# A change to a kernel

A Trainium2 kernel in Tile. Each change is traced through the code before it is run; then its result is given, and at the end why.

## The inputs

From the reference program:

~~~python
D_MODEL = 1024
BATCH = 1
SEQ = 512
DEPTH = 1
N_MEM = 256
EPS = 1e-6
MLSTM_HEADS = 4
MLSTM_HEAD_DIM = D_MODEL // MLSTM_HEADS
MLSTM_DIM = MLSTM_HEADS * MLSTM_HEAD_DIM
MLSTM_CHUNK = 128
CONV_WIDTH = 4
SGU_GROUPS = 8
SGU_GROUP_DIM = D_MODEL // SGU_GROUPS
SGU_DIM = SGU_GROUPS * SGU_GROUP_DIM
SGU_CHUNK = 128
N_BRANCH = 2
IN_WIDTHS = (2 * MLSTM_DIM, MLSTM_DIM, MLSTM_DIM, MLSTM_HEADS, MLSTM_HEADS, SGU_DIM, SGU_DIM, N_BRANCH * D_MODEL)
IN_DIM = sum(IN_WIDTHS)
SPLIT_POINTS = tuple(int(s) for s in np.cumsum(IN_WIDTHS)[:-1])
XATTN_HEADS = 4
XATTN_HEAD_DIM = D_MODEL // XATTN_HEADS
XATTN_DIM = XATTN_HEADS * XATTN_HEAD_DIM
MOE_GROUPS = 4
EXPERTS_PER_GROUP = 8
N_EXPERTS = MOE_GROUPS * EXPERTS_PER_GROUP
MOE_TOPK = 2
EXPERT_FF = D_MODEL // 2
MOE_BLOCK = 128
kernel_name = 'hybrid_mlstm_sgu_xattn_hmoe'
~~~

The reference program's inputs, by name, type and shape:

~~~text
x: float32 [1, 512, 1024]
mem: float32 [1, 256, 1024]
norm_mix_g: float32 [1, 1024]
w_in: float32 [1, 1024, 8200]
b_gate: float32 [1, 2048]
b_if: float32 [1, 8]
conv_w: float32 [1, 4, 2048]
conv_b: float32 [1, 2048]
mh_norm_g: float32 [1, 1024]
sgu_norm_g: float32 [1, 1024]
w_s: float32 [1, 8, 128, 128]
b_s: float32 [1, 8, 128]
w_out: float32 [1, 1024, 1024]
norm_x_g: float32 [1, 1024]
norm_mem_g: float32 [1, 1024]
w_xq: float32 [1, 1024, 1024]
w_xkv: float32 [1, 1024, 2048]
w_xo: float32 [1, 1024, 1024]
norm_moe_g: float32 [1, 1024]
w_rg: float32 [1, 1024, 4]
b_rg: float32 [1, 4]
w_re: float32 [1, 1024, 32]
b_re: float32 [1, 32]
w1: float32 [1, 32, 1024, 512]
w3: float32 [1, 32, 1024, 512]
w2: float32 [1, 32, 512, 1024]
norm_f_g: float32 [1024]
~~~

## The kernel

This version passes the check below. Parts that the changes do not touch are left out, as marked.

~~~python
from collections import deque
from contextlib import ExitStack
import numpy as np
import concourse.bass as bass
import concourse.tile as tile
from concourse import mybir
from concourse._compat import with_exitstack
import concourse._compat as _compat
def _warn_once_fixed(msg, *args, **kwargs):
    pass
_compat.warn_once_per_call_stack = _warn_once_fixed
_compat.log.warn_once_per_call_stack = _warn_once_fixed
try:
    import concourse.bass as _b
    _b.log.warn_once_per_call_stack = _warn_once_fixed
except Exception:
    pass
F32 = mybir.dt.float32
F32R = mybir.dt.float32r
BF = mybir.dt.bfloat16
I32 = mybir.dt.int32
AF = mybir.ActivationFunctionType
OP = mybir.AluOpType
AX = mybir.AxisListType
P = 128
D = 1024
S = 512
T = S // P
NMEM = 256
TM = NMEM // P
H = 4
DH = 256
EPS = 1e-6
NE = 32
FF = 512
CAP = 64
BIG = 1e30
SLOT = 2048
NSLOT = 17
LATE = 4
NAMES = {}
@with_exitstack
def trunk(ctx: ExitStack, tc: tile.TileContext, a: dict, out: bass.AP, dbg=None):
    nc = tc.nc
    PE, DV, AC, PO = nc.tensor, nc.vector, nc.scalar, nc.gpsimd
    cst = ctx.enter_context(tc.tile_pool(name="cst", bufs=1))
    big = ctx.enter_context(tc.tile_pool(name="big", bufs=1))
    psp = ctx.enter_context(tc.tile_pool(name="psp", bufs=1, space=bass.MemoryType.PSUM))
    ctx.enter_context(tc.manual_schedule())
    def dump(name, ap):
        if dbg is not None and name in dbg:
            nc.sync.dma_start(dbg[name], ap)
    def view(pool, shape, dt, name, tag, bufs, width):
        free = shape[1:]
        NAMES.setdefault(tag, set()).add(name)
        n = int(np.prod(free))
        t = pool.tile([P, n], dt, name=name, tag=tag, bufs=bufs, padded_shape=[P, width])[0:shape[0]]
        if len(free) == 2:
            t = t.rearrange("p (a b) -> p a b", b=free[1])
        elif len(free) == 3:
            t = t.rearrange("p (a b c) -> p a b c", b=free[1], c=free[2])
        return t
    def slot(shape, dt=F32, name="m8"):
        return view(big, shape, dt, name, "m8", NSLOT, SLOT * (2 if dt == BF else 1))
    def k4(shape, dt=F32, name="k4"):
        return view(big, shape, dt, name, "k4", 6, 1028)
    def k2(shape, dt=F32, name="k2"):
        return view(big, shape, dt, name, "k2", 10, (S + 3) * (2 if dt == BF else 1))
    def sm(shape, dt=F32, name="sm"):
        return view(big, shape, dt, name, "sm", 24, 16)
    def md(shape, dt=F32, name="md"):
        return view(big, shape, dt, name, "md", 6, 128)
    def bank(shape, dt=F32, name="ps"):
        return view(psp, shape, dt, name, "ps", 8, 512)
    def rows(w, r0, n, c0, nc_):
        return w[r0:r0 + n, c0:c0 + nc_].rearrange("(k p) c -> p k c", p=P)
    w_in, w_out, w_xq, w_xkv, w_xo = (a[n][0] for n in ("w_in", "w_out", "w_xq", "w_xkv", "w_xo"))
    x_sb = cst.tile([P, T, D], F32, name="x_sb")
    xr = a["x"][0].rearrange("(t p) d -> p t d", p=P)
    def load_x(t):
        nc.sync.dma_start(x_sb[:, t], xr[:, t])
    load_x(0)
    def bcast(v, n, tl):
        nc.gpsimd.dma_start(tl, bass.AP(tensor=v.tensor, offset=v.offset, ap=[[0, P], [1, n]]))
    def gain(name, src, eng=None):
        g = k4([P, D], name=name)
        (eng or nc.gpsimd).dma_start(g, bass.AP(tensor=src.tensor, offset=src.offset, ap=[[0, P], [1, D]]))
        return g
    g_mix = gain("g_mix", a["norm_mix_g"], nc.scalar)
    ident = cst.tile([P, P], F32, name="ident")
    PO.memset(ident, 0.0)
    PO.affine_select(ident, ident, pattern=[[-1, P]], base=0, channel_multiplier=1,
                     compare_op=OP.not_equal, fill=1.0)
    mhalf = cst.tile([P, 16], F32, name="mhalf")
    PO.memset(mhalf, -0.5)
    class Stream:
        def __init__(self, items):
            self.items, self.raw, self.cut = items, {}, {}
        def load(self, i):
            if i < len(self.items) and i not in self.raw:
                w, r0, c0 = self.items[i]
                t = slot([P, 4, 512], name="raw")
                nc.sync.dma_start(t, rows(w, r0, 512, c0, 512))
                self.raw[i] = t
        def split(self, i):
            if i < len(self.items) and i not in self.cut:
                self.load(i)
                raw = self.raw[i]
                hi = slot([P, 4, 512], F32R, name="whi")
                lo = slot([P, 4, 512], F32R, name="wlo")
                for q in range(2):
                    s = slice(2 * q, 2 * q + 2)
                    AC.copy(hi[:, s], raw[:, s])
                    DV.tensor_sub(lo[:, s], raw[:, s], hi[:, s].bitcast(F32))
                self.cut[i] = (hi, lo)
        def at(self, i):
            self.split(i)
            return self.cut[i]
        def ahead(self, i):
            self.split(i + 1)
            self.load(i + 2)
            self.load(i + 3)
    Q0, V0, O0, I0, U0, SV0, G0 = 0, 2048, 3072, 4096, 4104, 5128, 6152
    order = []
    def blk(w, c0):
        order.extend([(w, 0, c0), (w, 512, c0)])
    for hb in range(2):
        c = hb * 512
# ... lines 129 to 147 left out
    def nxt():
        r = ws.at(pos[0])
        pos[0] += 1
        return r
    def ahead():
        ws.ahead(pos[0] - 1)
    side = deque()
    def pump(n=1):
        while n > 0 and side:
            try:
                next(side[0])
                n -= 1
            except StopIteration:
                side.popleft()
    def drain():
        pump(10 ** 6)
    def rstd_of(ssq, n, width):
        m = sm([P, n], name="ms")
        DV.tensor_scalar(m, ssq, 1.0 / width, EPS, op0=OP.mult, op1=OP.add)
        r = sm([P, n], name="rs")
        PO.tensor_tensor(r, m, mhalf[:, :n], op=OP.pow)
        return r
    def norm_tok(src, g, dst):
        ssq = sm([P, 1], name="ssq")
        AC.activation(dst, src, AF.Square, accum_out=ssq)
        r = rstd_of(ssq, 1, D)
        DV.scalar_tensor_tensor(dst, src, r, g, op0=OP.mult, op1=OP.mult)
    def transposed(src, hi, lo, t):
        ps = bank([P, 4, P], name="pT")
        for k in range(4):
            PE.transpose(ps[:, k], src[:, k * P:(k + 1) * P], ident)
        ts = slice(t * P, (t + 1) * P)
        AC.copy(hi[:, :, ts], ps)
        DV.tensor_sub(lo[:, :, ts], ps, hi[:, :, ts].bitcast(F32))
    def xparts(n=S):
        return ([slot([P, 4, n], F32R, name=f"xh{i}") for i in range(2)],
                [slot([P, 4, n], F32R, name=f"xl{i}") for i in range(2)])
    def turn(xs, parts, t):
        for i in range(2):
            transposed(xs[:, i * 512:(i + 1) * 512], parts[0][i], parts[1][i], t)
    def norms(n, src, g, parts):
        xs = None
        for t in range(n + 1):
            new = None
            if t < n:
                new = k4([P, D], name="xs")
                norm_tok(src(t), g, new)
            if xs is not None:
                turn(xs, parts, t - 1)
            xs = new
            yield
    def three(ps, lh, ll, rh, rl, first, last):
        PE.matmul(ps, lh, rh, start=first, stop=False)
        PE.matmul(ps, ll, rh, start=False, stop=False)
        PE.matmul(ps, lh, rl, start=False, stop=last)
    def tok_unit(ps, parts, kh, w, t, first, last):
        hi, lo = w
        ts = slice(t * P, (t + 1) * P)
        for k in range(4):
            three(ps, parts[0][kh][:, k, ts], parts[1][kh][:, k, ts], hi[:, k], lo[:, k],
                  first and k == 0, last and k == 3)
    def block_tok(parts, evac, nt=T, pre=None, pumps=1):
        ps = {}
        for kh in range(2):
# ... lines 212 to 214 left out
            for t in range(nt):
# ... lines 216 to 220 left out
                if kh == 1:
                    evac(t, ps[t])
                if pre and t == 0:
                    ahead()
                pump(pumps)
    def block_T(parts, evac, pumps=1):
        ps = {}
        for kh in range(2):
            hi, lo = nxt()
            ahead()
            for m in range(4):
                if kh == 0:
                    ps[m] = bank([P, 512], name="acc")
                ms = slice(m * P, (m + 1) * P)
                for k in range(4):
                    first, last = kh == 0 and k == 0, kh == 1 and k == 3
                    xh, xl = parts[0][kh][:, k], parts[1][kh][:, k]
                    PE.matmul(ps[m], hi[:, k, ms], xh, start=first, stop=False)
                    PE.matmul(ps[m], hi[:, k, ms], xl, start=False, stop=False)
                    PE.matmul(ps[m], lo[:, k, ms], xh, start=False, stop=last)
                if kh == 1:
                    evac(m, ps[m])
# ... lines 243 to 250 left out
    def norm0(t):
        x0[t] = k4([P, D], name="xs")
        norm_tok(x_sb[:, t], g_mix, x0[t])
    norm0(0)
    ws.split(0)
    vrow = md([96, P], name="vrow")
    nc.scalar.dma_start(vrow[0:64], a["conv_w"][0].rearrange("j (c p) -> (j c) p", p=P))
# ... lines 258 to 260 left out
    vec = cst.tile([P, 96], F32, name="vec")
    wif = cst.tile([P, 8, 8], F32, name="wif")
    nc.scalar.dma_start(wif, w_in[:, I0:I0 + 8].rearrange("(k p) c -> p k c", p=P))
    bif = cst.tile([64, 1], F32, name="bif")
# ... lines 265 to 267 left out
    maskbig = md([P, P], name="maskbig")
    PO.memset(maskbig, 0.0)
    PO.affine_select(maskbig, maskbig, pattern=[[1, P]], base=0, channel_multiplier=-1,
                     compare_op=OP.is_ge, fill=BIG)
    sel = k2([4, 4, P], name="sel")
    PO.memset(sel, 1.0)
    PO.affine_select(sel, sel, pattern=[[-1, 4], [0, P]], base=0, channel_multiplier=1,
                     compare_op=OP.is_equal, fill=0.0)
    ones_r = md([4, P], name="ones_r")
    PO.memset(ones_r, 1.0)
    def pre0(t):
        if t + 1 < T:
            norm0(t + 1)
        turn(x0[t], xn, t)
# ... lines 282 to 286 left out
    def v_block(hb):
        for hh in range(2):
            vt[2 * hb + hh] = k4([P, T, DH + 1], name="v")
            PO.memset(vt[2 * hb + hh][:, :, DH:DH + 1], 1.0)
        def evac(t, ps):
            for hh in range(2):
                AC.copy(vt[2 * hb + hh][:, t, 0:DH], ps[:, hh * DH:(hh + 1) * DH])
        block_tok(xn, evac, pre=pre0 if hb == 0 else None)
# ... lines 295 to 297 left out
        def evac(m, ps):
            cb = which * 8 + hb * 4 + m
            xp = k2([P, S + 3], name="xp")
            PO.memset(xp[:, 0:3], 0.0)
            AC.copy(xp[:, 3:], ps)
            acc = k2([P, S], name="cacc")
            AC.activation(acc, ps, AF.Identity, bias=vec[:, 64 + cb:65 + cb],
                          scale=vec[:, 48 + cb:49 + cb])
            for j in (2, 1, 0):
                DV.scalar_tensor_tensor(acc, xp[:, j:j + S], vec[:, j * 16 + cb:j * 16 + cb + 1],
                                        acc, op0=OP.mult, op1=OP.add)
            AC.activation(dst[:, m], acc, AF.Silu)
        block_T(xn, evac)
    def if_block():
# ... lines 312 to 319 left out
        ps = bank([P, S], name="pif")
# ... lines 321 to 331 left out
        AC.activation(e, e, AF.Exp, scale=-1.0)
        AC.activation(e, e, AF.Ln, bias=1.0)
        DV.scalar_tensor_tensor(f, f, 0.0, e, op0=OP.min, op1=OP.subtract)
# ... lines 335 to 368 left out
        cols = cst.tile([P, 14, 4], F32, name="cols")
# ... lines 370 to 378 left out
        for hh in range(2):
# ... lines 380 to 419 left out
    def o_block(hb):
        og[hb] = slot([P, T, 512], name="og")
        def evac(t, ps):
            AC.activation(og[hb][:, t], ps, AF.Sigmoid)
        block_tok(xn, evac)
    def gate_evac(c0, use):
        bg = k2([P, 512], name="bg")
        bcast(a["b_gate"][0, c0:c0 + 512], 512, bg)
        def evac(t, ps):
            z = k2([P, 512], name="gz")
            DV.tensor_tensor(z, ps, bg, op=OP.add)
            AC.activation(z, z, AF.Sigmoid)
            use(t, z)
        return evac
# ... lines 434 to 437 left out
        PO.affine_select(wsn, wsn, pattern=[[0, 8], [-1, P]], base=0, channel_multiplier=1,
                         compare_op=OP.is_ge, fill=0.0)
# ... lines 440 to 463 left out
        def use(t, z, hb=hb):
            DV.tensor_mul(og[hb][:, t], og[hb][:, t], z)
# ... lines 466 to 471 left out
    svq = cst.tile([P, 2, T], F32, name="svq")
    def sv_block(hb):
        sv[hb] = slot([P, T, 512], name="sv")
        def evac(t, ps):
            AC.activation(sv[hb][:, t], ps, AF.Gelu_apprx_tanh)
            sq = k2([P, 512], name="sq")
            AC.activation(sq, sv[hb][:, t], AF.Square, accum_out=svq[:, hb, t:t + 1])
        block_tok(xn, evac)
# ... lines 480 to 491 left out
    def u_block(hb):
        ub[hb] = slot([P, T, 512], name="ub")
        def evac(t, ps):
            AC.activation(ub[hb][:, t], ps, AF.Gelu_apprx_tanh)
        block_tok(xn, evac)
    def mix(hb):
        for gl in range(4):
            g = hb * 4 + gl
            gs = slice(gl * P, (gl + 1) * P)
            ps = bank([P, T, P], name="mixp")
            PE.matmul(ps, sgw["t"][:, g], sv[hb][:, :, gs], start=True, stop=True)
            DV.scalar_tensor_tensor(ub[hb][:, :, gs], ps, vec[:, 80 + g:81 + g], ub[hb][:, :, gs],
                                    op0=OP.add, op1=OP.mult)
            yield
# ... lines 506 to 508 left out
        def use(t, z, hb=hb):
            DV.tensor_mul(z, z, ub[hb][:, t])
            DV.tensor_add(ya[hb][:, t], ya[hb][:, t], z)
# ... lines 512 to 514 left out
    def half_tok(parts, kh, c, pumps=1):
        w = nxt()
        ahead()
        for t in range(T):
            ps = bank([P, 512], name="acc")
            tok_unit(ps, parts, kh, w, t, True, True)
            xs = x_sb[:, t, c * 512:(c + 1) * 512]
            DV.tensor_add(xs, xs, ps)
            pump(pumps)
# ... lines 524 to 527 left out
    def side_y1():
        for t in range(T):
            transposed(ya[1][:, t], yT[0][1], yT[1][1], t)
            yield
# ... lines 532 to 534 left out
    def mem_src(t):
        return mem_sb[t]
# ... lines 537 to 550 left out
    def half_load(w, r0, nr, name):
        k = nr // P
        t = slot([P, k, 2048 // k], name=name)
        nc.sync.dma_start(t, w(r0, nr))
        return t
    def block_loads(tag, e):
        def of(w):
            if isinstance(e, int):
                return lambda r0, n: w[e, r0:r0 + n].rearrange("(k p) c -> p k c", p=P)
            return lambda r0, n: w[bass.ds(e, 1), r0:r0 + n].rearrange("o (k p) c -> p (o k) c", p=P)
        r = []
        for kh in range(2):
            for n, w in (("1", w1), ("3", w3)):
                r.append(((tag, n, kh), lambda w=w, kh=kh, n=n: half_load(of(w), kh * 512, 512, "we" + n)))
        for kh in range(2):
            r.append(((tag, "2", kh), lambda kh=kh: half_load(of(w2), kh * 256, 256, "we2")))
        return r
    todo = deque()
    for e in range(NE):
        todo.extend(block_loads(e, e))
    def moe_load(n):
        for _ in range(min(n, len(todo))):
            k, f = todo.popleft()
            wt[k] = f()
    kt = slot([P, 8, NMEM], name="kt")
    vm = slot([P, TM, D], name="vm")
    xq_in = xparts()
    def later(f):
        yield
        f()
        yield
    side.append(norms(T, lambda t: x_sb[:, t], g_x, xq_in))
    for c in range(4):
        def evac(t, ps, c=c):
            if c >= 2:
                AC.copy(vm[:, t, (c - 2) * 512:(c - 1) * 512], ps)
                return
            kr = k2([P, 512], name="kr")
            AC.copy(kr, ps)
            def turn_k():
                pt = bank([P, 4, P], name="pT")
                for k in range(4):
                    PE.transpose(pt[:, k], kr[:, k * P:(k + 1) * P], ident)
                DV.tensor_copy(kt[:, 4 * c:4 * c + 4, t * P:(t + 1) * P], pt)
            side.append(later(turn_k))
# ... lines 596 to 599 left out
    def attn(hb):
        pTs, prs = {}, {}
        def score(hh, tp):
            h = 2 * hb + hh
            ps = bank([P, 2, NMEM], name="xs")
            for tt in range(2):
                t = 2 * tp + tt
                for c in range(2):
                    PE.matmul(ps[:, tt], qx[hb][:, 2 * hh + c, t * P:(t + 1) * P],
                              kt[:, 2 * h + c], start=c == 0, stop=c == 1)
            nm = sm([P, 2], name="nm")
            DV.tensor_reduce(nm, ps, axis=AX.X, op=OP.max, negate=True)
            DV.tensor_scalar(nm, nm, DH ** -0.5, None, op0=OP.mult)
            pr = k2([P, 2, NMEM], name="pr")
            sms = sm([P, 2], name="sms")
            for tt in range(2):
                AC.activation(pr[:, tt], ps[:, tt], AF.Exp, bias=nm[:, tt:tt + 1], scale=DH ** -0.5,
                              accum_out=sms[:, tt:tt + 1])
            rc = sm([P, 2], name="rcx")
            DV.reciprocal(rc, sms)
            for tt in range(2):
                DV.tensor_scalar(pr[:, tt], pr[:, tt], rc[:, tt:tt + 1], None, op0=OP.mult)
            prs[hh, tp] = pr
        def turn_p(hh, tp):
            if tp == 0:
                pTs[hh] = k4([P, TM, S], name="pT_sb")
            pr = prs[hh, tp]
            pt = bank([P, TM, 2, P], name="pT")
            for m in range(TM):
                for tt in range(2):
                    PE.transpose(pt[:, m, tt], pr[:, tt, m * P:(m + 1) * P], ident)
            AC.copy(pTs[hh][:, :, tp * 256:(tp + 1) * 256], pt.rearrange("p m a b -> p m (a b)"))
        def pv(hh, eb):
            h = 2 * hb + hh
            ps = bank([P, S], name="po")
            for m in range(TM):
                PE.matmul(ps, vm[:, m, h * DH + eb * P:h * DH + (eb + 1) * P], pTs[hh][:, m],
                          start=m == 0, stop=m == TM - 1)
            kk = 2 * hh + eb
            AC.copy(oT[0][hb][:, kk], ps)
            DV.tensor_sub(oT[1][hb][:, kk], ps, oT[0][hb][:, kk].bitcast(F32))
        for f, hh, i in ((score, 0, 0), (score, 0, 1), (score, 1, 0), (turn_p, 0, 0), (score, 1, 1),
# ... lines 642 to 645 left out
    for hb in range(2):
        qx[hb] = slot([P, 4, S], name="qx")
        def evac(m, ps, hb=hb):
            AC.copy(qx[hb][:, m], ps)
        block_T(xq_in, evac, pumps=2)
        drain()
# ... lines 652 to 656 left out
    wr = cst.tile([P, 8, 36], F32, name="wr")
    nc.gpsimd.dma_start(wr[:, :, 0:4], a["w_rg"][0].rearrange("(k p) c -> p k c", p=P))
    nc.gpsimd.dma_start(wr[:, :, 4:36], a["w_re"][0].rearrange("(k p) c -> p k c", p=P))
    br = cst.tile([P, 36], F32, name="br")
    bcast(a["b_rg"][0], 4, br[:, 0:4])
    bcast(a["b_re"][0], 32, br[:, 4:36])
    io8 = cst.tile([P, 8], F32, name="io8")
    PO.iota(io8, pattern=[[1, 8]], base=-8, channel_multiplier=0, allow_small_or_imprecise_dtypes=True)
    io64 = cst.tile([P, CAP], F32, name="io64")
    PO.iota(io64, pattern=[[1, CAP]], base=0, channel_multiplier=0, allow_small_or_imprecise_dtypes=True)
    io7 = cst.tile([P, 7], F32, name="io7")
    PO.iota(io7, pattern=[[CAP, 7]], base=CAP, channel_multiplier=0, allow_small_or_imprecise_dtypes=True)
    io32 = cst.tile([P, NE], F32, name="io32")
    PO.iota(io32, pattern=[[1, NE]], base=0, channel_multiplier=0, allow_small_or_imprecise_dtypes=True)
    tri = cst.tile([P, P], BF, name="tri")
    PO.memset(tri, 1.0)
    PO.affine_select(tri, tri, pattern=[[1, P]], base=0, channel_multiplier=-1, compare_op=OP.is_gt, fill=0.0)
    identb = cst.tile([P, P], BF, name="identb")
    AC.copy(identb, ident)
    onesb = cst.tile([P, P], BF, name="onesb")
    PO.memset(onesb, 1.0)
    g_col = vec[:, 88:96]
    DV.tensor_tensor(wr, wr, g_col[:, :, None].to_broadcast([P, 8, 36]), op=OP.mult)
    lg = cst.tile([P, T, 36], F32, name="lg")
    ssq2 = cst.tile([P, T, 2], F32, name="ssq2")
    x3 = []
    xT, rr, xd = {}, {}, {}
    def r_half(t, i):
        ps = bank([P, 4, P], name="pT")
        for k in range(4):
            PE.transpose(ps[:, k], x_sb[:, t, (4 * i + k) * P:(4 * i + k + 1) * P], ident)
        sq = k2([P, 512], name="sq")
        AC.activation(sq, x_sb[:, t, i * 512:(i + 1) * 512], AF.Square, accum_out=ssq2[:, t, i:i + 1])
        xT[t, i] = k2([P, 4, P], name="xT")
        AC.copy(xT[t, i], ps)
        if i == 1:
            sq_ = sm([P, 1], name="sq2")
            DV.tensor_add(sq_, ssq2[:, t, 0:1], ssq2[:, t, 1:2])
            rr[t] = rstd_of(sq_, 1, D)
    def r_logits(t):
        pl = bank([P, 36], name="pl")
        for k in range(8):
            PE.matmul(pl, xT[t, k // 4][:, k % 4], wr[:, k], start=k == 0, stop=k == 7)
        DV.scalar_tensor_tensor(lg[:, t], pl, rr[t], br, op0=OP.mult, op1=OP.add)
    def r_parts0(t):
        AC.activation(x3[0][:, t], x_sb[:, t], AF.Copy, scale=rr[t])
        xd[t] = k4([P, D], name="xd")
        if t < T - 1:
            DV.scalar_tensor_tensor(xd[t], x_sb[:, t], rr[t], x3[0][:, t], op0=OP.mult, op1=OP.subtract)
        else:
            AC.activation(xd[t], x_sb[:, t], AF.Copy, scale=rr[t])
            PO.tensor_tensor(xd[t], xd[t], x3[0][:, t], op=OP.subtract)
    def r_parts1(t):
        AC.copy(x3[1][:, t], xd[t])
        PO.tensor_tensor(x3[2][:, t], xd[t], x3[1][:, t], op=OP.subtract)
    def routing(i):
        yield
        for t in range(T - 1):
            r_half(t, i)
            if i == 1 and t >= 1:
                r_logits(t - 1)
                r_parts0(t - 1)
                if t >= 2:
                    r_parts1(t - 2)
            yield
        r_half(T - 1, i)
    side.append(routing(0))
    half_tok(oT, 1, 0)
    moe_load(NSLOT - 12)
    x3.extend(slot([P, T, D], BF, name=f"x3{i}") for i in range(3))
    side.append(routing(1))
    half_tok(oT, 1, 1)
    drain()
    r_logits(T - 2)
    r_parts0(T - 2)
    r_logits(T - 1)
    r_parts1(T - 3)
    r_parts0(T - 1)
    r_parts1(T - 2)
    r_parts1(T - 1)
    moe_load(4)
    dump("x2", x_sb)
    dump("lg", lg)
    def b2(ap, shape):
        return ap.to_broadcast(shape)
    def first_max(v, n, nm):
        m = sm([P, T, 1], name="mx" + nm)
        DV.tensor_reduce(m, v, axis=AX.X, op=OP.max)
        eq = md([P, T, n], name="eq" + nm)
        DV.tensor_tensor(eq, v, b2(m, [P, T, n]), op=OP.is_equal)
        io = io8[:, None, 0:n].to_broadcast([P, T, n])
        DV.tensor_tensor(eq, eq, io, op=OP.mult)
        ix = sm([P, T, 1], name="ix" + nm)
        DV.tensor_reduce(ix, eq, axis=AX.X, op=OP.min)
        oh = md([P, T, n], name="oh" + nm)
        DV.tensor_tensor(oh, io, b2(ix, [P, T, n]), op=OP.is_equal)
        return m, oh
    gl, el = lg[:, :, 0:4], lg[:, :, 4:36]
    gm, goh = first_max(gl, 4, "g")
    em = md([P, T, 4, 8], name="em")
    DV.tensor_tensor(em, el.rearrange("p t (g e) -> p t g e", g=4),
                     goh[:, :, :, None].to_broadcast([P, T, 4, 8]), op=OP.mult)
    eg = md([P, T, 8], name="eg")
    DV.tensor_reduce(eg, em.rearrange("p t g e -> p t e g"), axis=AX.X, op=OP.add)
    m1, oh1 = first_max(eg, 8, "1")
    eg2 = md([P, T, 8], name="eg2")
    DV.scalar_tensor_tensor(eg2, oh1, -3e38, eg, op0=OP.mult, op1=OP.add)
    m2, oh2 = first_max(eg2, 8, "2")
    def spread(dst, src):
        DV.tensor_tensor(dst.rearrange("p t (g e) -> p t g e", g=4),
                         goh[:, :, :, None].to_broadcast([P, T, 4, 8]),
                         src[:, :, None, :].to_broadcast([P, T, 4, 8]), op=OP.mult)
    ch = md([P, T, 8], name="ch")
    DV.tensor_add(ch, oh1, oh2)
    A = cst.tile([P, T, NE], BF, name="A")
    spread(A, ch)
    pp = bank([P, 5, NE], name="pp")
    for t in range(T + 1):
        for s in range(min(t + 1, T)):
            PE.matmul(pp[:, t], tri if s == t else onesb, A[:, s], start=s == 0,
                      stop=s == min(t, T - 1))
    off_ = md([P, T, NE], name="offm")
    DV.tensor_scalar(off_, A, 4096.0, -4096.0, op0=OP.mult, op1=OP.add)
    posm = cst.tile([P, T, NE], F32, name="posm")
    DV.tensor_tensor(posm, pp[:, 0:T], off_, op=OP.add)
    dump("posm", posm)
    def gating():
        ge = md([P, T, 4], name="gexp")
        DV.tensor_tensor(ge, gl, b2(gm, [P, T, 4]), op=OP.subtract)
        AC.activation(ge, ge, AF.Exp)
        gs = sm([P, T, 1], name="gsum")
        DV.tensor_reduce(gs, ge, axis=AX.X, op=OP.add)
        dd = sm([P, T, 1], name="dd")
        DV.tensor_sub(dd, m2, m1)
        AC.activation(dd, dd, AF.Exp)
        den = sm([P, T, 1], name="den")
        DV.scalar_tensor_tensor(den, dd, 1.0, gs, op0=OP.add, op1=OP.mult)
        g1 = sm([P, T, 1], name="g1")
        DV.reciprocal(g1, den)
        g2 = sm([P, T, 1], name="g2")
        DV.tensor_mul(g2, g1, dd)
        gt8 = md([P, T, 8], name="gt8")
        DV.tensor_tensor(gt8, oh1, b2(g1, [P, T, 8]), op=OP.mult)
        gt8b = md([P, T, 8], name="gt8b")
        DV.tensor_tensor(gt8b, oh2, b2(g2, [P, T, 8]), op=OP.mult)
        DV.tensor_add(gt8, gt8, gt8b)
        gate = md([P, T, NE], name="gate")
        spread(gate, gt8)
        for i in range(3):
            DV.tensor_copy(g3[:, :, :, i], gate)
            if i < 2:
                DV.tensor_sub(gate, gate, g3[:, :, :, i])
        nx = k2([P, NE, 7], name="nx")
        cnt = md([P, NE], name="cntf")
        DV.tensor_copy(cnt, pp[:, T])
        DV.tensor_tensor(nx, cnt[:, :, None].to_broadcast([P, NE, 7]),
                         io7[:, None, :].to_broadcast([P, NE, 7]), op=OP.is_gt)
        nxr = md([P, NE], name="nxr")
        DV.tensor_reduce(nxr, nx, axis=AX.X, op=OP.add)
        DV.tensor_copy(flag, nxr)
        one = md([P, NE], name="one")
        DV.tensor_scalar(one, io32, float(LATE), None, op0=OP.is_ge)
        DV.tensor_sub(nxr, nxr, one)
        DV.tensor_scalar(nxr, nxr, 0.0, None, op0=OP.max)
        DV.memset(one, 1.0)
        DV.tensor_tensor_scan(cume, one, nxr, 0.0, op0=OP.mult, op1=OP.add)
    g3 = cst.tile([P, T, NE, 3], BF, name="g3")
    cume = cst.tile([P, NE], F32, name="cume")
    flag = cst.tile([P, NE], I32, name="flag")
    def over(j, name):
        le = md([P, NE], name="le")
        DV.tensor_scalar(le, cume, j, None, op0=OP.is_le)
        ej = sm([P, 1], name="ej")
        DV.tensor_reduce(ej, le, axis=AX.X, op=OP.add)
        DV.tensor_tensor(le, le, cume, op=OP.mult)
        b = sm([P, 1], name="bj")
        DV.tensor_reduce(b, le, axis=AX.X, op=OP.max)
        DV.tensor_sub(b, b, j)
        DV.tensor_scalar(b, b, float(CAP), -float(CAP), op0=OP.mult, op1=OP.add)
        lt = sm([P, 1], name="lt")
        DV.tensor_scalar(lt, ej, float(LATE), -float(CAP), op0=OP.is_ge, op1=OP.mult)
        DV.tensor_add(b, b, lt)
        oe = md([P, NE], name="oe")
        DV.tensor_scalar(oe, io32, ej, None, op0=OP.is_equal)
        ei = cst.tile([P, 1], I32, name="ei" + name)
        DV.tensor_scalar(ei, ej, float(NE - 1), None, op0=OP.min)
        pr = md([P, T, NE], name="opr")
        DV.tensor_tensor(pr, posm, oe[:, None, :].to_broadcast([P, T, NE]), op=OP.mult)
        cur = cst.tile([P, T, 1], F32, name="cur" + name)
        DV.tensor_reduce(cur, pr, axis=AX.X, op=OP.add)
        DV.tensor_scalar(cur, cur, b, None, op0=OP.add)
        gg = cst.tile([P, T, 1, 3], BF, name="gov" + name)
        gp = k2([P, T, 3, NE], name="gp")
        for t in range(T):
            DV.tensor_tensor(gp[:, t], g3[:, t].rearrange("p e q -> p q e"),
                             oe[:, None, :].to_broadcast([P, 3, NE]), op=OP.mult)
        with nc.allow_low_precision("one of the summands is not zero"):
            DV.tensor_reduce(gg[:, :, 0], gp, axis=AX.X, op=OP.add)
        return ei, cur, gg
    def onehot(oh, i, ps_):
        DV.tensor_tensor(oh[:, :, i], io64[:, None, :].to_broadcast([P, T, CAP]),
                         ps_.to_broadcast([P, T, CAP]), op=OP.is_equal)
    def gather(oh, i, n, xg, h, ps=None):
        if ps is None:
            ps = bank([P, 4, n * CAP], name="pg")
        for k in range(4):
            kk = 4 * h + k
            for t in range(T):
                for q in range(3):
                    PE.matmul(ps[:, k], x3[q][:, t, kk * P:(kk + 1) * P],
                              oh[:, t, i:i + n].rearrange("p n c -> p (n c)"),
                              start=t == 0 and q == 0, stop=t == T - 1 and q == 2)
        DV.tensor_tensor(xg[:, 4 * h:4 * h + 4, i * CAP:(i + n) * CAP], ps,
                         g_col[:, 4 * h:4 * h + 4, None].to_broadcast([P, 4, n * CAP]), op=OP.mult)
    def gates_of(oh, gs_, pg=None):
        n = len(gs_)
        if pg is None:
            pg = bank([P, n, 3], name="pgate")
        for i, g in enumerate(gs_):
            for t in range(T):
                PE.matmul(pg[64:128, i], oh[:, t, i], g(t), start=t == 0, stop=t == T - 1)
        gc = sm([P, n], name="gc")
        DV.tensor_reduce(gc[64:128], pg[64:128], axis=AX.X, op=OP.add)
        return gc
    def slots_T(oh, n):
        pt = bank([P, T, P], BF, name="pOT")
        for t in range(T):
            PE.transpose(pt[0:n * CAP, t], oh[:, t].rearrange("p n c -> p (n c)"), identb)
        oT_ = k2([P, T, P], F32R, name="ohT")
        AC.copy(oT_[0:n * CAP], pt[0:n * CAP])
        return oT_
    def up(w, xg, par, loads=0, ps=None):
        if ps is None:
            ps = bank([P, FF], name="h13")
        xs_ = slice(par * CAP, (par + 1) * CAP)
        for k in range(8):
            for i, n in enumerate("13"):
                PE.matmul(ps[i * 64:(i + 1) * 64], xg[:, k, xs_], w[n, k // 4][:, k % 4],
                          start=k == 0, stop=k == 7)
            if k % 4 == 3:
                moe_load(loads)
        return ps
    def act(ps, gc):
        si = k2([P, FF], name="si")
        AC.activation(si[64:128], ps[0:64], AF.Silu)
        hh = k2([P, FF], name="hh")
        DV.scalar_tensor_tensor(hh[64:128], ps[64:128], gc, si[64:128], op0=OP.mult, op1=OP.mult)
        return hh
    def turn_h(hh, pt=None):
        if pt is None:
            pt = bank([P, 4, 64], name="phT")
        for f in range(4):
            PE.transpose(pt[:, f], hh[64:128, f * P:(f + 1) * P], ident[64:128, 64:128])
        hT = k2([P, 4, 64], name="hT")
        AC.copy(hT, pt)
        return hT
    def down(w, hT, po=None):
        if po is None:
            po = bank([P, 512], name="po")
        for f in range(4):
            for dh in range(2):
                PE.matmul(po[dh * 64:(dh + 1) * 64], hT[:, f], w["2", f // 2][:, f % 2, dh * 512:(dh + 1) * 512],
                          start=f == 0, stop=f == 3)
        return po
    def parts(po, o_h, o_l, par):
        for dh in range(2):
            d_, s_ = slice(par * 64, par * 64 + 64), slice(dh * 64, dh * 64 + 64)
            AC.copy(o_h[dh][d_], po[s_])
            DV.tensor_sub(o_l[dh][d_], po[s_], o_h[dh][d_].bitcast(F32))
    def combine(oT_, o_h, o_l, n, ts=range(T)):
        r = slice(0, n * CAP)
        for t in ts:
            for dh in range(2):
                cs = slice(dh * 512, (dh + 1) * 512)
                ps = bank([P, 512], name="pc")
                PE.matmul(ps, oT_[r, t], o_h[dh][r], start=True, stop=False)
                PE.matmul(ps, oT_[r, t], o_l[dh][r], start=False, stop=True)
                DV.tensor_add(x_sb[:, t, cs], x_sb[:, t, cs], ps)
    def halves(f, name):
        t = f([P, 2, 512], F32R, name=name)
        return [t[:, 0], t[:, 1]]
    def block(w, pos_, gate_):
        pa, pb = bank([P, 512], name="pa"), bank([P, 512], name="pb")
        oh = k2([P, T, 1, CAP], BF, name="oh")
        onehot(oh, 0, pos_)
        xg = k2([P, 8, CAP], name="xg1")
        for h in range(2):
            gather(oh, 0, 1, xg, h, pa[:, 0:4 * CAP].rearrange("p (k c) -> p k c", k=4))
        gc = gates_of(oh, [gate_], pb[:, 0:3].rearrange("p (n q) -> p n q", n=1))
        oT_ = slots_T(oh, 1)
        hh = act(up(w, xg, 0, ps=pa), gc[64:128, 0:1])
        po = down(w, turn_h(hh, pb[:, 0:4 * CAP].rearrange("p (k c) -> p k c", k=4)), pa)
        o_h, o_l = halves(k4, "o_h"), halves(k4, "o_l")
        parts(po, o_h, o_l, 0)
        for t in range(T):
            for dh in range(2):
                cs = slice(dh * 512, (dh + 1) * 512)
                ps = (pb, pa)[dh]
                PE.matmul(ps, oT_[0:64, t], o_h[dh][0:64], start=True, stop=False)
                PE.matmul(ps, oT_[0:64, t], o_l[dh][0:64], start=False, stop=True)
                DV.tensor_add(x_sb[:, t, cs], x_sb[:, t, cs], ps)
    def of_expert(e):
        return {k[1:]: v for k, v in wt.items() if k[0] == e}
    def again(e, w):
        r = nc.values_load(flag[0:1, e:e + 1], min_val=0, max_val=7)
        with tc.If(r > 0):
            pos2 = sm([P, T, 1], name="pos2")
            DV.tensor_scalar(pos2, posm[:, :, e:e + 1], -float(CAP), None, op0=OP.add)
            block(w, pos2, lambda t: g3[:, t, e])
    def left():
        total = cst.tile([P, 1], I32, name="total")
        DV.tensor_copy(total, cume[:, NE - 1:NE])
        more = nc.values_load(total[0:1, 0:1], min_val=0, max_val=NE)
        jt = cst.tile([P, 1], F32, name="jt")
        PO.memset(jt, 0.0)
        with tc.For_i(0, more):
            ei1, cur1, gov1 = over(jt, "1")
            ov1 = nc.values_load(ei1[0:1, 0:1], engines=[mybir.EngineType.SP], min_val=0, max_val=NE - 1)
            w = {k[1:]: f() for k, f in block_loads("x", ov1)}
            block(w, cur1, lambda t: gov1[:, t, 0])
            DV.tensor_scalar(jt, jt, 1.0, None, op0=OP.add)
    oh = k2([P, T, 2, CAP], BF, name="oh")
    onehot(oh, 0, posm[:, :, 0:1])
    xg = k4([P, 8, 2 * CAP], name="xg")
    for h in range(2):
        gather(oh, 0, 1, xg, h)
    onehot(oh, 1, posm[:, :, 1:2])
    gating()
    gc = None
    late = None
    NB = NE // 2
    for p in range(NB):
        for par in range(2):
            e = 2 * p + par
            w = of_expert(e)
            ps = up(w, xg, par, 2 if e < LATE else 0)
            if gc is None:
                gc = gates_of(oh, [lambda t, e=e: g3[:, t, e] for e in (0, 1)])
                for h in range(2):
                    gather(oh, 1, 1, xg, h)
            hh = act(ps, gc[64:128, par:par + 1])
            if par == 0:
                if late:
                    combine(*late, ts=(0, 1))
                hT = turn_h(hh)
                oT_ = slots_T(oh, 2)
                if late:
                    combine(*late, ts=(2, 3))
                    late = None
                if p + 1 < NB:
                    ohn = k2([P, T, 2, CAP], BF, name="oh")
                    for i in range(2):
                        onehot(ohn, i, posm[:, :, e + 2 + i:e + 3 + i])
            elif p + 1 < NB:
                xgn = k4([P, 8, 2 * CAP], name="xg")
                gather(ohn, 0, 2, xgn, 0)
                hT = turn_h(hh)
                gcn = gates_of(ohn, [lambda t, f=f: g3[:, t, f] for f in (e + 1, e + 2)])
                gather(ohn, 0, 2, xgn, 1)
            else:
                again(e, w)
                hT = turn_h(hh)
            po = down(w, hT)
            if par == 0:
                o_h = halves(k4, "o_h")
                o_l = halves(k4, "o_l")
            parts(po, o_h, o_l, par)
            if e < LATE:
                moe_load(2)
            elif e < NE - 1:
                again(e, w)
                moe_load(6)
            if e == NE - 2:
                left()
        late = (oT_, o_h, o_l, 2)
        if p + 1 < NB:
            oh, xg, gc = ohn, xgn, gcn
        if p == NB - 2:
            g_f = gain("g_f", a["norm_f_g"])
    of = out[0].rearrange("(t p) d -> p t d", p=P)
    ys, rl = {}, {}
    def scaled(t):
        if t % 2 == 0:
            DV.scalar_tensor_tensor(ys[t], x_sb[:, t], rl[t], g_f, op0=OP.mult, op1=OP.mult)
        else:
            AC.activation(ys[t], x_sb[:, t], AF.Copy, scale=rl[t])
            PO.tensor_tensor(ys[t], ys[t], g_f, op=OP.mult)
        nc.sync.dma_start(of[:, t], ys[t])
    for t in range(T):
        combine(*late, ts=(t,))
        ys[t] = k4([P, D], name="yo")
        ssq = sm([P, 1], name="ssq")
        AC.activation(ys[t], x_sb[:, t], AF.Square, accum_out=ssq)
        rl[t] = rstd_of(ssq, 1, D)
        if t >= 1:
            scaled(t - 1)
    dump("x3", x_sb)
    scaled(T - 1)
_INS = ['x', 'mem', 'norm_mix_g', 'w_in', 'b_gate', 'b_if', 'conv_w', 'conv_b', 'mh_norm_g', 'sgu_norm_g',
        'w_s', 'b_s', 'w_out', 'norm_x_g', 'norm_mem_g', 'w_xq', 'w_xkv', 'w_xo', 'norm_moe_g', 'w_rg', 'b_rg',
        'w_re', 'b_re', 'w1', 'w3', 'w2', 'norm_f_g']
def kernel(**inputs):
    import concourse.bacc as _bacc
    from concourse.bass_utils import run_bass_kernel_spmd as _run
    nc = _bacc.Bacc("TRN2", target_bir_lowering=False, num_devices=1)
    arrays, args = {}, {}
    for name in _INS:
        v = np.ascontiguousarray(inputs[name])
        arrays[f"in_{name}"] = v
        args[name] = nc.dram_tensor(f"in_{name}", v.shape, mybir.dt.from_np(v.dtype), kind="ExternalInput").ap()
    o = nc.dram_tensor("out_0", (1, S, D), F32, kind="ExternalOutput").ap()
    with tile.TileContext(nc) as tc:
        trunk(tc, args, o)
    r = _run(nc, [arrays], core_ids=[0])
    return r.results[0]["out_0"]
~~~

## The check

Each version is built for the chip and then run in the instruction-level simulator with its race detector on. The run must end, and the outputs must be finite and agree with the reference within bounds. A version can fail by a data race, a semaphore race, a deadlock, NaN or inf, wrong values, a read of memory that it has not written, or a refusal by the build. The simulator fills memory that was never written with NaN and refuses most reads of bytes that still belong to an earlier tile. Tile gives a tile its slot at its first write; tiles of one tag take their slots in the order in which the code first writes them, while other ready work may be reordered; a deadlock over slots is found when the kernel is built.

## Change 1, to the kernel above

~~~diff
--- before.py
+++ after.py
@@ -967,14 +967,15 @@
         total = cst.tile([P, 1], I32, name="total")
         DV.tensor_copy(total, cume[:, NE - 1:NE])
         more = nc.values_load(total[0:1, 0:1], min_val=0, max_val=NE)
-        jt = cst.tile([P, 1], F32, name="jt")
-        PO.memset(jt, 0.0)
-        with tc.For_i(0, more):
-            ei1, cur1, gov1 = over(jt, "1")
-            ov1 = nc.values_load(ei1[0:1, 0:1], engines=[mybir.EngineType.SP], min_val=0, max_val=NE - 1)
-            w = {k[1:]: f() for k, f in block_loads("x", ov1)}
-            block(w, cur1, lambda t: gov1[:, t, 0])
-            DV.tensor_scalar(jt, jt, 1.0, None, op0=OP.add)
+        with tc.If(more > 0):
+            jt = cst.tile([P, 1], F32, name="jt")
+            PO.memset(jt, 0.0)
+            with tc.For_i(0, more):
+                ei1, cur1, gov1 = over(jt, "1")
+                ov1 = nc.values_load(ei1[0:1, 0:1], engines=[mybir.EngineType.SP], min_val=0, max_val=NE - 1)
+                w = {k[1:]: f() for k, f in block_loads("x", ov1)}
+                block(w, cur1, lambda t: gov1[:, t, 0])
+                DV.tensor_scalar(jt, jt, 1.0, None, op0=OP.add)
     oh = k2([P, T, 2, CAP], BF, name="oh")
     onehot(oh, 0, posm[:, :, 0:1])
     xg = k4([P, 8, 2 * CAP], name="xg")
@@ -1000,9 +1001,8 @@
                     combine(*late, ts=(0, 1))
                 hT = turn_h(hh)
                 oT_ = slots_T(oh, 2)
-                if late:
+                if late and p + 1 < NB:
                     combine(*late, ts=(2, 3))
-                    late = None
                 if p + 1 < NB:
                     ohn = k2([P, T, 2, CAP], BF, name="oh")
                     for i in range(2):
@@ -1014,7 +1014,9 @@
                 gcn = gates_of(ohn, [lambda t, f=f: g3[:, t, f] for f in (e + 1, e + 2)])
                 gather(ohn, 0, 2, xgn, 1)
             else:
+                combine(*late, ts=(2, 3))
                 again(e, w)
+                left()
                 hT = turn_h(hh)
             po = down(w, hT)
             if par == 0:
@@ -1026,32 +1028,37 @@
             elif e < NE - 1:
                 again(e, w)
                 moe_load(6)
-            if e == NE - 2:
-                left()
         late = (oT_, o_h, o_l, 2)
         if p + 1 < NB:
             oh, xg, gc = ohn, xgn, gcn
         if p == NB - 2:
             g_f = gain("g_f", a["norm_f_g"])
     of = out[0].rearrange("(t p) d -> p t d", p=P)
-    ys, rl = {}, {}
-    def scaled(t):
-        if t % 2 == 0:
-            DV.scalar_tensor_tensor(ys[t], x_sb[:, t], rl[t], g_f, op0=OP.mult, op1=OP.mult)
+    ys, sl, rl = {}, {}, {}
+    def l_square(t):
+        ys[t] = k4([P, D], name="yo")
+        sl[t] = sm([P, 1], name="ssq")
+        AC.activation(ys[t], x_sb[:, t], AF.Square, accum_out=sl[t])
+    def l_scale(t, cs, split):
+        y = ys[t][:, cs]
+        if split:
+            AC.activation(y, x_sb[:, t, cs], AF.Copy, scale=rl[t])
+            PO.tensor_tensor(y, y, g_f[:, cs], op=OP.mult)
         else:
-            AC.activation(ys[t], x_sb[:, t], AF.Copy, scale=rl[t])
-            PO.tensor_tensor(ys[t], ys[t], g_f, op=OP.mult)
-        nc.sync.dma_start(of[:, t], ys[t])
+            DV.scalar_tensor_tensor(y, x_sb[:, t, cs], rl[t], g_f[:, cs], op0=OP.mult, op1=OP.mult)
+        nc.sync.dma_start(of[:, t, cs], y)
     for t in range(T):
         combine(*late, ts=(t,))
-        ys[t] = k4([P, D], name="yo")
-        ssq = sm([P, 1], name="ssq")
-        AC.activation(ys[t], x_sb[:, t], AF.Square, accum_out=ssq)
-        rl[t] = rstd_of(ssq, 1, D)
         if t >= 1:
-            scaled(t - 1)
+            rl[t - 1] = rstd_of(sl[t - 1], 1, D)
+        l_square(t)
+        if t >= 2:
+            l_scale(t - 2, slice(0, D), False)
     dump("x3", x_sb)
-    scaled(T - 1)
+    rl[T - 1] = rstd_of(sl[T - 1], 1, D)
+    l_scale(T - 2, slice(0, D), False)
+    l_scale(T - 1, slice(512, D), True)
+    l_scale(T - 1, slice(0, 512), False)
 _INS = ['x', 'mem', 'norm_mix_g', 'w_in', 'b_gate', 'b_if', 'conv_w', 'conv_b', 'mh_norm_g', 'sgu_norm_g',
         'w_s', 'b_s', 'w_out', 'norm_x_g', 'norm_mem_g', 'w_xq', 'w_xkv', 'w_xo', 'norm_moe_g', 'w_rg', 'b_rg',
         'w_re', 'b_re', 'w1', 'w3', 'w2', 'norm_f_g']
~~~

### Trace

1. The diff, in order.
 - `left()`: `jt`, its memset and the `For_i` move under `tc.If(more > 0)`. Touches cst tile `jt`, and through `block` the tags k2, k4, sm, ps and m8.
 - par 0 of the pair loop: `combine(*late, ts=(2, 3))` now runs only for `p + 1 < NB`, and `late = None` is gone. Touches the k2 tile `oT_`, the k4 tiles `o_h`, `o_l`, the ps banks and x_sb.
 - The last `else` (e = 31): `combine(*late, ts=(2, 3))` before `again(e, w)`, then `left()`.
 - `if e == NE - 2: left()` removed.
 - Tail: `l_square`, `l_scale`, delayed `rstd_of`. Touches k4 "yo", sm "ssq", `g_f`, x_sb and output halves.

2. Does the guard on `left()` change values? `more` is `cume[:, 31]`. For 0 the loop made no trips before, so skipping it is equal. For 2, `jt` is memset to 0 inside the If, `over` reads it, and the trips run at 0 and 1. Writer and reader share the region, so `jt` has no uninitialised read. `total` and `more` stay outside. This closes on `PO.memset(jt, 0.0)`.

3. Is each late combine still made exactly once? `late` is rebound at the end of each p.
 - p = 0: `late` is None, so both tests are false.
 - p = 1: (0,1), then (2,3), with p = 0's tuple; par 1 has `p + 1 < NB` and makes no combine.
 - p = 14: the same with p = 13's tuple.
 - p = 15, par 0: (0,1) only, with p = 14's tuple. par 1 enters `else` and makes (2,3).
 The unset `late` is not used twice, because par 1 reads it only in that `else`. The sums are complete. What changes is lifetime: `o_h`, `o_l` and `oT_` of p = 14 now live until e = 31.

4. Does tag k4 (`"k4", 6, 1028`) have room for that lifetime? `halves` makes one tile of [P, 2, 512], 1024 elements, so `o_h` is one slot and `o_l` one slot. The users by the end of the loop:
 - p = 14, par 0: `o_h14`, `o_l14`, first written in `parts`.
 - p = 14, par 1: `xgn`, which becomes `xg15`.
 - end of p = 14: `g_f = gain("g_f", ...)`, a k4 tile first written by its DMA.
 - p = 15, par 0: `o_h15`, `o_l15`, first written by `parts(po, o_h, o_l, 0)`.
 After `parts` at e = 30 these are held: `xg15` (read by `up(w, xg, 1)` at e = 31), `g_f` (read in the tail), `o_h15` and `o_l15` (second half written at e = 31, read in the tail), `o_h14` and `o_l14` (read by the moved combine at e = 31). That is 6 of 6.

5. What comes next in code order at e = 30? `e < LATE` is false and `e < NE - 1` is 30 < 31, so `again(30, w)` is traced. Its `block` contains `o_h, o_l = halves(k4, "o_h"), halves(k4, "o_l")`, two further k4 tiles first written by `parts(po, o_h, o_l, 0)`. They need two free slots where there are none. Whether flag[30] is positive at run time does not matter, since the slots are given when the kernel is built.

6. Cross-check with the passing code. There, (2,3) ran at par 0 before `down`, so `o_h14` and `o_l14` were free. Held at `again(30)`: `xg15`, `g_f`, `o_h15`, `o_l15`, 4 slots, plus 2 for the block, 6 exactly. `left()` in the same place reused the block's 2. The count agrees with the constant 6, and there was no spare slot. The change adds 2 to a full tag.

7. Can any of the six be released early by reordering?
 - `o_h14`, `o_l14`: the last reader is `combine(*late, ts=(2, 3))` at e = 31. Each of its matmuls first-writes a bank "pc" of tag ps. The block's banks `pa`, `pb` and `pOT` of `again(30)` are earlier tiles of that same tag, so "pc" cannot be first-written before them. The block's instructions sit inside one `tc.If`, which is scheduled as a unit, so a later combine cannot slip between its bank writes and its `parts`.
 - `xg15`: `up` for e = 31 first-writes bank "h13", also after those banks in tag order, and so is stuck in the same way.
 - `g_f`: its readers are the tail scales, which need x_sb after every block.
 - `o_h15`, `o_l15`: read by the tail combine, later still.
 Each possible release lies behind the block that needs the slot. The block waits for the combine and the combine for the block: a cycle on every schedule.

8. Is k2 (10 slots) also short at `again(30)`? Outside, `ohT` of p = 14 and p = 15 are held. Inside the block are `oh`, `xg1`, `ohT`, `si`, `hh`, `hT`, at most 6 even if all were held. That is 8 of 10, so k2 adds no fault.

9. `left()` at e = 31, taken alone. m8: the 6 half loads of tag "x" beside the 2 `w2` tiles of expert 31, still due in `down`, and 3 `x3` tiles: 11 of NSLOT 17. k4 after the moved combine: `g_f`, `o_h15`, `o_l15` plus 2, with `xg15` already read by `up`: 5. `act` has read its bank before `left()`, so the block's `pa`, `pb` and `pOT` have room in 8. No fault starts here.

10. Tail, k4: `g_f`, `o_h15`, `o_l15` plus `ys`. t = 0, 1, 2 bring it to 4, 5, 6, and `l_scale(0)` is issued after `l_square(2)`. At t = 3, `ys[3]` can take a slot of `o_h15` or `o_l15`, which the combine of t = 3 reads last, or that of `ys[0]`, whose scale and output DMA are already written earlier in the code. So the tail fits, just.

11. Tail, values: `rl[0]` is made at t = 1 from `sl[0]`, before `l_scale(0)` at t = 2; `rl[1]` at t = 2; `rl[2]` at t = 3; `rl[3]` after the loop. Scales cover t = 0, 1 in the loop, then 2, then 3 in columns 512:1024 and 0:512. Each output column is written once. `PO.tensor_tensor(y, y, g_f[:, cs], op=OP.mult)` has only SBUF operands, which suits GpSimd, since the Trainium skill, "PSUM — Partial Sum Buffer", bars that engine from PSUM only. `y` is written by `AC.activation` before that read. Nothing fails here.

12. Weighing. Guard, sums, operands and tail all close. The k4 demand at `again(30)` is 8 tiles against 6 slots, with every release placed after the block, and it does not depend on data or timing. The forecast is a slot deadlock, found while the kernel is being built. The remaining doubt is only whether the scheduler could hoist the combine past the If, which the order within tag ps argues against.

Verdict before the run: it deadlocks (chance of passing: 4 in 100).

### Result

The version deadlocked.

~~~text
DeadlockException: Deadlock detected!
Tile o_h_14237 (needed by I-14084, BassTileConditionalBlock from kernel.py::962) is waiting for a slot of tag 'k4' of pool 'big' (bufs=6); all of that tag's slots are held by g_f_14002, o_h_13429, o_h_14064, o_l_13430, o_l_14065, xg_13665.
If the tiles on a line above must be live at the same time, raise bufs= for their tag or give some of them another tag.
  line 1075, in kernel: with tile.TileContext(nc) as tc:
~~~

## Trying a fix

Steps 4, 5 and 7 found it: o_h_14237 is the block tile of again(30); o_h_13429 and o_l_13430 are pair 14's, beside o_h_14064, o_l_14065, xg_13665 and g_f_14002. Pair 14's last combine has to precede again(30), yet can stay after parts.

~~~diff
--- before.py
+++ after.py
@@ -1015,5 +1015,4 @@
                 gather(ohn, 0, 2, xgn, 1)
             else:
-                combine(*late, ts=(2, 3))
                 again(e, w)
                 left()
@@ -1027,4 +1026,6 @@
                 moe_load(2)
             elif e < NE - 1:
+                if e == NE - 2:
+                    combine(*late, ts=(2, 3))
                 again(e, w)
                 moe_load(6)
~~~

At e = 30 parts fills k4 to 6 of 6; the combine then ends the life of pair 14's two tiles, and the block takes those slots. late is still pair 14's tuple there, so each sum is made once. left() at e = 31 needs 5 of k4 and 11 of m8, and the tail reaches 6. The nested loop under tc.If has not been built yet and is the main remaining risk. Chance of passing: 86 in 100.

The patched version passed the check.

The run confirms the patch cures the fault for the check: the build finds slots for every tile and the outputs agree. The patched version was not run on a chip. Given up is part of the delay: the second half of pair 14's combine no longer reaches e = 31. Restoring `if late:` at par 0 would also free the two slots before the block, provided the combine of (2, 3) in the last `else` is removed as well, since otherwise that combine is still the last reader of pair 14's two tiles, and pair 14's half is added twice.

## Why change 1 failed

The deciding rule is that a tag has `bufs` slots, given when the kernel is built, and that tiles of one tag are first written in code order. It comes from the given slot rules, and the message applies it. The flag's run-time value plays no part. Before the change, `if late:` at par 0 made the combine ahead of `down`, `parts` and the block, so two slots were free when the block asked.

On a chip. The build stops while the instructions are being ordered, so no program exists and nothing reaches a chip.

The trace in hindsight. The cause was reached, and steps 4, 5 and 7 decided it. One detail of step 7 is loose: the two matmuls of a (t, dh) pair share one bank "pc", and the first of them first-writes it. The order within tag ps that the step rests on is unchanged. The result settles the doubt left in step 12 about hoisting the combine. The patched version keeps the `If` guard, `left()` at e = 31 and the new tail, and it passes, which agrees with steps 2, 9, 10 and 11 for the three together; no run tested any of them alone.

To carry over. When the last reader of a tile is moved later past a conditional or looped block that first-writes tiles of the same tag, count every tile of that tag that is live there, including prefetched ones such as `g_f`, and add those that the block itself first-writes. Count them even if a conditional block rarely runs, since its slots are assigned at build time.
